# A change to a kernel

A Trainium2 kernel in Tile for eight cores. Each change is traced through the code before it is run; then its result is given, and at the end why.

## The inputs

From the reference program:

~~~python
D_MODEL = 1024
BATCH = 1
SEQ = 512
DEPTH = 1
D_MIX = D_MODEL
MLSTM_WIDTH = D_MIX // 2
MLSTM_HEADS = 4
MLSTM_HEAD_DIM = MLSTM_WIDTH // MLSTM_HEADS
MLSTM_CHUNK = 64
CONV_WIDTH = 4
POOL_WIDTH = D_MIX - MLSTM_WIDTH
POOL_WINDOWS = (2, 4, 8, 16)
POOL_GROUPS = len(POOL_WINDOWS)
POOL_GROUP_DIM = POOL_WIDTH // POOL_GROUPS
N_IN = 4 * MLSTM_WIDTH + 2 * MLSTM_HEADS + POOL_WIDTH
N_EXPERTS = 32
TOP_K = 4
D_FF = D_MODEL
SWIGLU_LIMIT = 7.0
SWIGLU_ALPHA = 1.702
EXPERT_BLOCK = 128
EPS = 1e-5
kernel_name = "hybrid_mlstm_pool_moe_block"
_drawn_inputs = setup_float32
def setup_float32(seed: int = 0) -> dict:
    key = jax.random.key(0)
    ks = jax.random.split(key, 20)
    f32 = jnp.float32
    L_, D, E, F, H = DEPTH, D_MODEL, N_EXPERTS, D_FF, MLSTM_HEADS
    nrm = lambda k, shape, s: jax.random.normal(k, shape, f32) * s
    x = jax.random.normal(ks[0], (BATCH, SEQ, D), f32)
    norm1_g = 1.0 + nrm(ks[1], (L_, D), 0.02)
    w_in = nrm(ks[2], (L_, D, N_IN), D ** -0.5)
    ig_b = nrm(ks[3], (L_, H), 0.1)
    fg_b = jnp.broadcast_to(jnp.linspace(3.0, 6.0, H, dtype=f32), (L_, H)) + nrm(ks[4], (L_, H), 0.1)
    conv_w = nrm(ks[5], (L_, CONV_WIDTH, 2 * MLSTM_WIDTH), CONV_WIDTH ** -0.5)
    head_norm_g = 1.0 + nrm(ks[6], (L_, MLSTM_WIDTH), 0.02)
    pool_w = nrm(ks[7], (L_, POOL_GROUPS, POOL_GROUP_DIM, POOL_GROUP_DIM), POOL_GROUP_DIM ** -0.5)
    pool_scale = 1.0 + nrm(ks[8], (L_, POOL_WIDTH), 0.02)
    w_out = nrm(ks[9], (L_, D_MIX, D), D_MIX ** -0.5)
    norm2_g = 1.0 + nrm(ks[10], (L_, D), 0.02)
    w_router = nrm(ks[11], (L_, D, E), D ** -0.5)
    b_router = nrm(ks[12], (L_, E), 0.01)
    w_gate = nrm(ks[13], (L_, E, D, F), D ** -0.5)
    b_gate = nrm(ks[14], (L_, E, F), 0.01)
    w_up = nrm(ks[15], (L_, E, D, F), D ** -0.5)
    b_up = nrm(ks[16], (L_, E, F), 0.01)
    w_down = nrm(ks[17], (L_, E, F, D), F ** -0.5)
    b_down = nrm(ks[18], (L_, E, D), 0.01)
    normf_g = 1.0 + nrm(ks[19], (D,), 0.02)
    return {"x": x, "norm1_g": norm1_g, "w_in": w_in, "ig_b": ig_b, "fg_b": fg_b,
            "conv_w": conv_w, "head_norm_g": head_norm_g, "pool_w": pool_w,
            "pool_scale": pool_scale, "w_out": w_out, "norm2_g": norm2_g,
            "w_router": w_router, "b_router": b_router, "w_gate": w_gate,
            "b_gate": b_gate, "w_up": w_up, "b_up": b_up, "w_down": w_down,
            "b_down": b_down, "normf_g": normf_g}
def setup_float32(seed=0):
    import zlib
    import numpy as np
    out = dict(_drawn_inputs(seed))
    spreads = {}
    factors = {'ig_b': 64.0,
     'head_norm_g': 2.67,
     'b_router': 2.748,
     'b_gate': 25.351,
     'b_up': 26.509,
     'b_down': 24.212,
     'normf_g': 22.781,
     'pool_scale': 2.836}
    for name, (base, spread) in spreads.items():
        noise = np.random.default_rng([zlib.crc32(name.encode()), seed]).standard_normal(out[name].shape)
        drawn = base * np.exp(spread * noise) if base else spread * noise
        out[name] = __import__('jax').numpy.asarray(drawn.astype(out[name].dtype))
    for name, factor in factors.items():
        out[name] = (out[name] * factor).astype(out[name].dtype)
    return out
def setup_inputs():
    return {k: jnp.asarray(v).astype(jnp.bfloat16) for k, v in setup_float32(0).items()}
~~~

## The kernel

This version passes the check below. Parts that the changes do not touch are left out, as marked.

~~~python
import numpy as np
import ml_dtypes
from concourse import bass, mybir
from concourse import replica_groups as groups
F32 = mybir.dt.float32
BF = mybir.dt.bfloat16
ALU = mybir.AluOpType
ACT = mybir.ActivationFunctionType
GROUP = [list(range(8))]
EPS = 1e-5
CAP = 128
WINDOWS = (2, 4, 8, 16)
def input_shard_spec():
    e8 = ("core_a", "core_b", "hbm")
    h4 = ("core_a", "core_b")
    return {
        "ig_b": (None, h4), "fg_b": (None, h4), "head_norm_g": (None, h4),
        "pool_w": (None, h4, None, None), "pool_scale": (None, h4),
        "w_gate": (None, e8, None, None), "b_gate": (None, e8, None),
        "w_up": (None, e8, None, None), "b_up": (None, e8, None),
        "w_down": (None, e8, None, None),
    }
def _tables():
    i = np.arange(128)
    ident = np.eye(128, dtype=np.float32)
    upper = (i[:, None] <= i[None, :]).astype(np.float32)
    pair = ((i[:, None] % 64) == (i[None, :] % 64)).astype(np.float32)
# ... lines 28 to 48 left out
def kernel(tc, ins, outs):
    nc = tc.nc
    ve, sc, pe, gp, sp = nc.vector, nc.scalar, nc.tensor, nc.gpsimd, nc.sync
# ... lines 52 to 58 left out
    pid = sp.partition_id()
# ... lines 60 to 65 left out
    with ExitStack() as top:
        cp = top.enter_context(tc.sbuf_pool(name="const", bufs=1))
        wp = top.enter_context(tc.sbuf_pool(name="wexp", bufs=8))
        pp = top.enter_context(tc.psum_pool(name="ps", bufs=8))
        def bank(name):
            return pp.tile([128, 512], F32, name=name, tag="ps")
        def bank16(name):
            return pp.tile([128, 1024], BF, name=name, tag="ps")
        c32 = cp.tile([128, 640], F32, name="c32")
        c16 = cp.tile([128, 640], BF, name="c16")
        ones16 = cp.tile([128, 128], BF, name="ones16")
        ident, upper, pair, ones32, maskneg = (c32[:, k * 128:(k + 1) * 128] for k in range(5))
        ident16, upper16, pair16, ustrict, iota = (c16[:, k * 128:(k + 1) * 128] for k in range(5))
        vecs = cp.tile([128, 96], F32, name="vecs")
# ... lines 80 to 83 left out
        core = cp.tile([128, 2], F32, name="core")
        igb = cp.tile([128, 1], BF, name="igb")
        fgb = cp.tile([128, 1], BF, name="fgb")
        mhalf = cp.tile([128, 4], F32, name="mhalf")
        x2b = cp.tile([128, 512], F32, name="x2b")
        gfrow = cp.tile([128, 512], BF, name="gfrow")
        gall = cp.tile([128, 8, 32], BF, name="gall")
        h2all = cp.tile([128, 8, 512], BF, name="h2all")
        junkw = cp.tile([128, 512], BF, name="junkw")
# ... lines 93 to 96 left out
        dummy = cp.tile([1, 1], F32, name="dummy")
# ... lines 98 to 101 left out
        xh = wp.tile([128, 8, 1024], BF, name="xh", tag="w")
        x_sb = xh[:, 0:4, :]
        hT = xh[:, 4:8, :].rearrange("p a (b t) -> p (a b) t", b=2)
        stage = mp.tile([18, 128], BF, name="stage")
        stage2 = mp.tile([64, 128], BF, name="stage2")
        gst = mp.tile([8, 128], BF, name="gst")
        sp.dma_start(out=c16[:, 0:128], in_=b16d[:, 0:128])
        sp.dma_start(out=x_sb[:, 0, :], in_=x[0:128, :])
        sp.dma_start(out=gst[:], in_=ins["norm1_g"][0].rearrange("(k p) -> k p", p=128))
# ... lines 111 to 113 left out
        w_vu = mp.tile([128, 8, 258], BF, name="w_vu")
        w_q = mp.tile([128, 8, 128], BF, name="w_q")
        w_k = mp.tile([128, 8, 128], BF, name="w_k")
        w_o = mp.tile([128, 8, 128], BF, name="w_o")
        wg8 = mp.tile([128, 8, 8], BF, name="wg8")
        w_inr = w_in.rearrange("(k p) c -> p k c", p=128)
        sp.dma_start(out=wg8[:], in_=w_inr[:, :, 2048:2056])
        sp.dma_start(out=w_vu[:, :, 0:128], in_=w_inr[:, :, bass.ds(h * 128 + 1024, 128)])
        sp.dma_start(out=w_vu[:, :, 128:256], in_=w_inr[:, :, bass.ds(h * 128 + 2056, 128)])
        sp.dma_start(out=c16[:, 128:640], in_=b16d[:, 128:640])
        sp.dma_start(out=w_k[:], in_=w_inr[:, :, bass.ds(h * 128 + 512, 128)])
        sp.dma_start(out=w_q[:], in_=w_inr[:, :, bass.ds(h * 128, 128)])
        sp.dma_start(out=igb[:], in_=ins["ig_b"][:, :].to_broadcast([128, 1]))
        sp.dma_start(out=fgb[:], in_=ins["fg_b"][:, :].to_broadcast([128, 1]))
        sp.dma_start(out=stage[8:12, :], in_=ins["conv_w"][0][:, bass.ds(h * 128, 128)])
        sp.dma_start(out=stage[12:16, :], in_=ins["conv_w"][0][:, bass.ds(h * 128 + 512, 128)])
        sp.dma_start(out=stage[16:17, :], in_=ins["head_norm_g"][:, :])
        sp.dma_start(out=stage[17:18, :], in_=ins["pool_scale"][:, :])
        sp.dma_start(out=w_o[:], in_=w_inr[:, :, bass.ds(h * 128 + 1536, 128)])
        sp.dma_start(out=core[:], in_=cored[bass.ds(pid, 1), :, :].rearrange("o p c -> (o p) c"))
        bpool = mp.tile([128, 512], BF, name="bpool")
        sp.dma_start(out=bpool[:], in_=poold[bass.ds(h, 1), :, :].rearrange("o p c -> (o p) c"))
        poolw = mp.tile([128, 128], BF, name="poolw")
        sp.dma_start(out=poolw[:], in_=ins["pool_w"][0, 0])
        w_out = wp.tile([128, 8, 1024], BF, name="w_out", tag="w")
# ... lines 139 to 143 left out
        x_mine = mp.tile([128, 512], BF, name="x_mine")
        g2row = mp.tile([128, 512], BF, name="g2row")
        wr16 = mp.tile([128, 8, 32], BF, name="wr16")
        brow = mp.tile([128, 32], BF, name="brow")
        bdn = mp.tile([32, 1024], BF, name="bdn")
        def later(d):
            tc.add_manual_dep(d.ins, norm_done.ins.name, mybir.DependencyInfo(
                mybir.DependencyClass.Sync, mybir.DependencyReason.DATA), reason="norm scale first")
        def small_loads():
            for hf in range(2):
                cols = slice(hf * 512, hf * 512 + 512)
                rows = slice(hf * 64, hf * 64 + 64)
                later(gp.dma_start(out=x_mine[rows, :], in_=x[bass.ds(pid_g64, 64), cols]))
                later(gp.dma_start(out=g2row[rows, :], in_=ins["norm2_g"][0:1, cols].to_broadcast([64, 512])))
                later(gp.dma_start(out=gfrow[rows, :], in_=ins["normf_g"][cols].unsqueeze(0).to_broadcast([64, 512])))
            later(gp.dma_start(out=wr16[:], in_=ins["w_router"][0].rearrange("(k p) e -> p k e", p=128)))
            later(gp.dma_start(out=brow[:], in_=ins["b_router"][:, :].to_broadcast([128, 32])))
            later(gp.dma_start(out=stage2[0:32, :], in_=ins["b_gate"][0].rearrange("e (k p) -> (e k) p", p=128)))
            later(gp.dma_start(out=stage2[32:64, :], in_=ins["b_up"][0].rearrange("e (k p) -> (e k) p", p=128)))
            later(gp.dma_start(out=bdn[:], in_=ins["b_down"][0]))
        W = {}
        stream = []
        def stream_load(dst, src, ahead=4):
            d = sp.dma_start(out=dst, in_=src)
            if len(stream) >= ahead:
                tc.add_manual_dep(d.ins, stream[-ahead].ins.name, mybir.DependencyInfo(
                    mybir.DependencyClass.Sync, mybir.DependencyReason.DATA), reason="few loads in flight")
            stream.append(d)
        for e in range(4):
            for step, nm in enumerate(("w_gate", "w_up", "w_down")):
                t = wp.tile([128, 8, 1024], BF, name=f"{nm}{e}", tag="w")
# ... lines 175 to 183 left out
                else:
                    for q in range(2):
                        for k in range(0, 8, 4):
                            for f in range(2):
                                cs = slice(f * 512 + q * 256, f * 512 + q * 256 + 256)
                                stream_load(t[:, k:k + 4, cs], src[:, k:k + 4, cs])
        pe_order = ExitStack()
        pe_order.enter_context(tc.manual_schedule(engines={mybir.EngineType.PE}))
        gp.tensor_copy(c32[:, 0:384], c16[:, 0:384])
        gp.tensor_scalar(maskneg, upper16, -1.0, 1e30, ALU.add, ALU.mult)
        def warm(n):
            wps = bank("warm")
            for _ in range(n):
                pe.matmul(wps[:], junkw[:, 0:128], junkw[:], start=True, stop=True)
        ss = mp.tile([128, 4], F32, name="ss")
        rs = mp.tile([128, 4], F32, name="rs")
        for tt in range(4):
            tps = bank16("tps")
            for k in range(8):
                pe.transpose(tps[:, k * 128:(k + 1) * 128], x_sb[:, tt, k * 128:(k + 1) * 128], ident16)
            if tt == 0:
                vps = bank16("vps")
                pe.transpose(vps[:, 0:8], gst[:], ident16[0:8, 0:8])
                ve.tensor_copy(vecs[:, 0:8], vps[:, 0:8])
            ve.tensor_tensor(hT[:, :, tt * 128:(tt + 1) * 128], tps[:].rearrange("p (k t) -> p k t", k=8),
                             g1.unsqueeze(2).to_broadcast([128, 8, 128]), ALU.mult)
            junk = mp2.tile([128, 1024], BF, name="junk", tag="th")
            sc.activation(junk[:], x_sb[:, tt, :], ACT.Square, accum_out=ss[:, tt:tt + 1])
            gp.tensor_scalar(ss[:, tt:tt + 1], ss[:, tt:tt + 1], 1.0 / 1024, EPS, ALU.mult, ALU.add)
            norm_done = gp.tensor_tensor(rs[:, tt:tt + 1], ss[:, tt:tt + 1], mhalf[:, 0:1], ALU.pow)
        warm(6)
        ve.tensor_copy(w_vu[:, :, 256:257], wg8[:, :, bass.ds(h_v, 1)])
        ve.tensor_copy(w_vu[:, :, 257:258], wg8[:, :, bass.ds(h_v + 4, 1)])
        vu = mp.tile([128, 4, 260], BF, name="vu")
        gz = mp.tile([128, 2, 4], F32, name="gz")
# ... lines 219 to 230 left out
        rb = mp.tile([128, 512], F32, name="rb")
        vps1 = bank16("vps1")
        pe.transpose(vps1[:, 0:18], stage[:], ident16[0:18, 0:18])
        ve.tensor_copy(vecs[:, 8:18], vps1[:, 8:18])
        def proj(w, name):
            ps = bank(name)
            for k in range(8):
                pe.matmul(ps[:], w[:, k, :], hT[:, k, :], start=k == 0, stop=k == 7)
            return ps
        diag = mp.tile([128, 2, 4, 128], BF, name="diag")
        for n, tap in ((1, ck), (0, cq)):
            for j in range(4):
                ve.tensor_scalar(diag[:, n, j, :], ident16, tap[:, j:j + 1], None, ALU.mult)
        pres = {}
        for n, w in ((1, w_k), (0, w_q)):
            pres[n] = mp.tile([128, 515], BF, name=f"pre{n}")
            gp.memset(pres[n][:, 0:3], 0.0)
        zi = mp.tile([128, 4], F32, name="zi")
        nf = mp.tile([128, 4], F32, name="nf")
        nfb = mp.tile([128, 1], F32, name="nfb")
        gp.tensor_scalar(nfb[:], fgb[:], -1.0, None, ALU.mult)
        sc.activation(nf[:], gz[:, 1, :], ACT.Softplus, bias=nfb[:], scale=-1.0)
        ve.tensor_scalar(zi[:], gz[:, 0, :], igb[:], None, ALU.add)
        sc.copy(rb[:], rbp[:])
        for tt in range(4):
            sc.activation(vu[:, tt, :].rearrange("p (a c) -> p a c", a=2)[:, :, 0:128],
                          vups[tt][:, 0:256].rearrange("p (a c) -> p a c", a=2), ACT.Copy, scale=rs[:, tt:tt + 1])
        small_loads()
        kps = proj(w_k, "kps")
# ... lines 260 to 262 left out
        bps = bank("bps")
        pe.matmul(bps[:, 0:4], upper, nf[:], start=True, stop=False)
        for t0 in range(3):
            pe.matmul(bps[:, t0 + 1:4], ones32, nf[:, t0:t0 + 1].to_broadcast([128, 3 - t0]), start=False, stop=t0 == 2)
        b_sb = mp.tile([128, 4], F32, name="b_sb")
        a_sb = mp.tile([128, 4], F32, name="a_sb")
        ve.tensor_tensor(a_sb[:], zi[:], bps[:, 0:4], ALU.add)
        ve.tensor_copy(b_sb[:], bps[:, 0:4])
        aps = bank("aps")
        pe.transpose(aps[0:4, 0:128], a_sb[:], ident)
        mrow = mp.tile([4, 128], F32, name="mrow")
        negrow = mp.tile([4, 128], F32, name="negrow")
        gp.memset(negrow[:], -1e30)
        ve.tensor_tensor_scan(mrow[:], aps[0:4, 0:128], negrow[:], -1e30, ALU.max, ALU.max)
        def conv(n, s_name):
            cps = bank("cps")
            for j in range(4):
                pe.matmul(cps[:], diag[:, n, j, :], pres[n][:, j:j + 512], start=j == 0, stop=j == 3)
            th = mp2.tile([128, 512], F32, name="th")
            sc.activation(th[:], cps[:], ACT.Tanh, scale=0.5)
            s = mp.tile([128, 512], BF, name=s_name)
            ve.scalar_tensor_tensor(s[:], th[:], 1.0, cps[:], ALU.add, ALU.mult)
            return s
        ks = conv(1, "ks")
# ... lines 287 to 291 left out
        carry = mp.tile([128, 4], F32, name="carry")
# ... lines 293 to 295 left out
        mb = mp.tile([128, 512], F32, name="mb")
        for tt in range(4):
            ve.tensor_scalar(mb[:, tt * 128:(tt + 1) * 128], mbp[:, tt * 128:(tt + 1) * 128], carry[:, tt:tt + 1], None, ALU.max)
        emm = mp.tile([128, 4], F32, name="emm")
        leps = mp.tile([128, 1], F32, name="leps")
        gp.memset(leps[:], float(np.log(EPS)))
        ve.tensor_tensor(emm[:], mcol[:, 0:4], carry[:], ALU.max)
        ve.tensor_tensor(emm[:], emm[:], b_sb[:], ALU.subtract)
        qs = conv(0, "qs")
        sc.activation(emm[:], emm[:], ACT.Exp, bias=leps[:], scale=-2.0)
        ops = proj(w_o, "ops")
        kscale = 0.25 * 128 ** -0.5
        sb = []
        for st in range(4):
            n = 512 - 128 * st
            em = mp2.tile([128, 512], F32, name="em")
            dm = mp2.tile([128, 128], F32, name="dm")
            ve.tensor_tensor(dm[:], maskneg, mb[:, st * 128:(st + 1) * 128], ALU.subtract)
            sc.activation(em[:, 0:128], dm[:], ACT.Exp, bias=a_sb[:, st:st + 1])
            if n > 128:
                sc.activation(em[:, 128:n], mb[:, (st + 1) * 128:512], ACT.Exp, bias=a_sb[:, st:st + 1], scale=-1.0)
            sps = bank("sps")
            pe.matmul(sps[:, 0:n], ks[:, st * 128:(st + 1) * 128], qs[:, st * 128:512], start=True, stop=True)
            s = mp.tile([128, n], BF, name=f"sb{st}")
            ve.scalar_tensor_tensor(s[:], sps[:, 0:n], kscale, em[:, 0:n], ALU.mult, ALU.mult)
            sb.append(s)
        og = mp.tile([128, 512], F32, name="og")
        ve.tensor_tensor(og[:], ops[:], rb[:], ALU.mult)
        sc.activation(og[:], og[:], ACT.Tanh, scale=0.5)
        hg = mp.tile([128, 1], F32, name="hg")
        ve.tensor_scalar(hg[:], hng, core[:, 1:2], 0.5, ALU.mult, ALU.mult)
        gp.tensor_scalar(og[:], og[:], 1.0, hg[:], ALU.add, ALU.mult)
        plp = bank("plp")
        for tt in range(4):
            sl = plp[:, tt * 128:(tt + 1) * 128]
            if tt == 0:
                pe.matmul(sl, vu[:, 0, 130:258], bpool[:, 256:384], start=True, stop=False)
                pe.matmul(sl, vu[:, 0, 130:258], bpool[:, 384:512], start=False, stop=True)
            else:
                pe.matmul(sl, vu[:, tt, 130:258], bpool[:, 0:128], start=True, stop=False)
                pe.matmul(sl, vu[:, tt - 1, 130:258], bpool[:, 128:256], start=False, stop=True)
        pooled = mp.tile([128, 512], BF, name="pooled")
        sc.copy(pooled[:], plp[:])
        psj = mp.tile([128, 1], F32, name="psj")
        ve.tensor_scalar(psj[:], psc, core[:, 0:1], None, ALU.mult)
        ypj = mp.tile([128, 512], F32, name="ypj")
        mxp = bank("mxp")
        pe.matmul(mxp[:], poolw[:], pooled[:], start=True, stop=True)
        sc.activation(ypj[:], mxp[:], ACT.Copy, scale=psj[:])
        stats = mp.tile([128, 4, 6], F32, name="stats")
        aggr = mp.tile([128, 4, 2], F32, name="aggr")
        dd = mp.tile([128, 4], F32, name="dd")
        tvar = mp.tile([128, 4], F32, name="tvar")
        nums = []
        for pr in range(2):
# ... lines 351 to 356 left out
            nums.append(nps)
            c2 = slice(pr * 2, pr * 2 + 2)
            sc.activation(dd[:, c2], nps[:].rearrange("p (i c) -> p i c", i=2)[:, :, 128], ACT.Square, scale=EPS ** 0.5)
            for i in range(2):
                tt = pr * 2 + i
# ... lines 362 to 365 left out
            for i in range(2):
                tt = pr * 2 + i
                ve.scalar_tensor_tensor(tvar[:, tt:tt + 1], dd[:, tt:tt + 1], emm[:, tt:tt + 1], aggr[:, tt, 1:2],
                                        ALU.max, ALU.add)
            gp.tensor_tensor(tvar[:, c2], tvar[:, c2], mhalf[:, 0:2], ALU.pow)
        nb = mp.tile([128, 4], F32, name="nb")
        ysrc = cp.tile([128, 8, 64], BF, name="ysrc")
        ytmp = mp2.tile([128, 512], F32, name="ytmp", tag="th")
        yps = bank16("yps")
        ysf = ysrc[:].rearrange("p s t -> p (s t)")
        for pr in range(2):
            c2 = slice(pr * 2, pr * 2 + 2)
            ve.scalar_tensor_tensor(nb[:, pr * 2 + 1:pr * 2 + 2], aggr[:, pr * 2 + 1, 0:1], -1.0,
                                    tvar[:, pr * 2 + 1:pr * 2 + 2], ALU.mult, ALU.mult)
            for i in range(2):
                tt = pr * 2 + i
                yn = mp2.tile([128, 128], BF, name="yn", bufs=4)
# ... lines 383 to 385 left out
                else:
                    sc.activation(yn[:], src, ACT.Identity, bias=nb[:, tt:tt + 1], scale=tvar[:, tt:tt + 1])
                pe.transpose(yps[:, tt * 128:(tt + 1) * 128], yn[:], ident16)
            hs = slice(pr * 256, pr * 256 + 256)
            ve.tensor_tensor(ytmp[:, hs], yps[:, hs], og[:, hs], ALU.mult)
            ve.tensor_tensor(ysf[:, hs], ytmp[:, hs], ypj[:, hs], ALU.add)
        yT = cp.tile([128, 8, 64], BF, name="yT")
        with tc.collective(replica_groups=GROUP, shared_outs=[yT[:]], sems=1) as cc:
            inc = cc.remote_dma_broadcast_einops(yT[:], ysrc[:], remote_sem=cc.sems[0], rearrange="R p S f -> S p R f")
            cc.wait_inc(cc.sems[0], inc, acquire=[yT[:]])
        xps = bank("xps")
        pe.matmul(xps[:], ident16, x_mine[:], start=True, stop=False)
        vps2 = bank16("vps2")
        pe.transpose(vps2[:, 0:64], stage2[:], ident16[0:64, 0:64])
        ve.tensor_copy(vecs[:, 26:90], vps2[:, 0:64])
        warm(8)
        for r in range(8):
            for hf in range(2):
                pe.matmul(xps[hf * 64:hf * 64 + 64, :], yT[:, r, :], w_out[:, r, hf * 512:hf * 512 + 512],
                          start=False, stop=r == 7)
        junk2 = mp2.tile([128, 512], BF, name="junk2", tag="th")
        ss2 = mp.tile([128, 2], F32, name="ss2")
        xg = mp.tile([128, 512], F32, name="xg")
        xhi = mp.tile([128, 512], BF, name="xhi")
        xlo = mp.tile([128, 512], BF, name="xlo")
        ve.tensor_tensor(xhi[:], xps[:], g2row[:], ALU.mult)
        sc.activation(junk2[:], xps[:], ACT.Square, accum_out=ss2[:, 0:1])
        ve.tensor_tensor(xg[:], xps[:], g2row[:], ALU.mult)
        ve.tensor_tensor(xlo[:], xg[:], xhi[:], ALU.subtract)
        pps = bank("pps")
        pe.matmul(pps[:, 0:1], pair, ss2[:, 0:1], start=True, stop=True)
        ve.tensor_scalar(ss2[:, 1:2], pps[:, 0:1], 1.0 / 1024, EPS, ALU.mult, ALU.add)
        r2 = mp.tile([128, 1], F32, name="r2")
        gp.tensor_tensor(r2[:], ss2[:, 1:2], mhalf[:, 0:1], ALU.pow)
        hsrc = cp.tile([128, 512], BF, name="hsrc")
        xT2 = mp.tile([128, 4, 2, 2, 64], BF, name="xT2")
        warm(3)
        for n, src in enumerate((xhi, xlo)):
            tp = bank16("tx")
            for c in range(4):
                pe.transpose(tp[:, c * 128:(c + 1) * 128], src[:, c * 128:(c + 1) * 128], ident16)
            i_ = tp[:, 0:512].rearrange("p (c f t) -> p c f t", c=4, f=2)
            if n == 0:
                ve.tensor_copy(xT2[:, :, :, 0, :], i_)
            else:
                sc.copy(xT2[:, :, :, 1, :], i_)
        sc.activation(hsrc[:], xg[:], ACT.Copy, scale=r2[:])
        pls = bank("pls")
        for k in range(8):
            pe.matmul(pls[:, 0:32], xT2[:, k % 4, k // 4].rearrange("p n t -> p (n t)"), wr16[:, k, :],
                      start=k == 0, stop=k == 7)
        pl = mp.tile([128, 32], F32, name="pl")
        ve.tensor_copy(pl[:], pls[:, 0:32])
        x2 = mp.tile([128, 512], F32, name="x2")
        sc.copy(x2[:], xps[:])
        lps = bank("lps")
        pe.matmul(lps[:, 0:32], pair, pl[:], start=True, stop=True)
        lg = mp.tile([128, 32], F32, name="lg")
        ve.scalar_tensor_tensor(lg[:], lps[:, 0:32], r2[:], brow[:], ALU.mult, ALU.add)
        mx = mp.tile([128, 8], F32, name="mx")
        ve.max(mx[:], lg[:])
        nm = mp.tile([128, 1], F32, name="nm")
        ve.tensor_scalar(nm[:], mx[:, 0:1], -1.0, None, ALU.mult)
        ex = mp.tile([128, 32], F32, name="ex")
        sc.activation(ex[:], lg[:], ACT.Exp, bias=nm[:])
        ge = mp.tile([128, 32], F32, name="ge")
        gs = mp.tile([128, 1], F32, name="gs")
        ve.scalar_tensor_tensor(ge[:], lg[:], mx[:, 3:4], ex[:], ALU.is_ge, ALU.mult, accum_out=gs[:])
        ve.reciprocal(gs[:], gs[:])
        gsrc = cp.tile([128, 32], BF, name="gsrc")
        ve.tensor_scalar(gsrc[:], ge[:], gs[:], None, ALU.mult)
        with tc.collective(replica_groups=GROUP, shared_outs=[gall[:], h2all[:]], sems=2) as cc:
            inc2 = cc.remote_dma_broadcast_einops(h2all[:], hsrc[:], remote_sem=cc.sems[1], repeat="R p f -> S p R f")
            inc = cc.remote_dma_broadcast_einops(gall[:], gsrc[:], remote_sem=cc.sems[0], repeat="R p f -> S p R f")
            cc.wait_inc(cc.sems[0], inc, acquire=[gall[:]])
            cc.wait_inc(cc.sems[1], inc2, acquire=[h2all[:]])
        warm(6)
        gtp = bank16("gtp")
        pe.transpose(gtp[0:32, 0:64], gsrc[0:64, :], ident16[0:64, 0:64])
        gT = mp.tile([32, 64], BF, name="gT")
        ve.tensor_copy(gT[:], gtp[0:32, 0:64])
        dps = bank("dps")
        for hf in range(2):
            pe.matmul(dps[hf * 64:hf * 64 + 64, :], gT[:], bdn[:, hf * 512:hf * 512 + 512], start=True, stop=True)
        ve.tensor_tensor(x2b[:], x2[:], dps[:], ALU.add)
        warm(6)
        mix.close()
        ep = top.enter_context(tc.sbuf_pool(name="moe", bufs=1, reuse_waits="tile"))
        ep2 = top.enter_context(tc.sbuf_pool(name="moe2", bufs=2, reuse_waits="tile"))
        hhs = [ep.tile([128, 8, 128], BF, name=f"hh{i}") for i in range(2)]
        gbuf = ep.tile([128, 8, 128], BF, name="gbuf")
        ubuf = ep.tile([128, 8, 128], BF, name="ubuf")
        tbuf = ep.tile([128, 8, 128], BF, name="tbuf")
        yT = [ep.tile([128, 8, 128], BF, name=f"yt{i}") for i in range(2)]
        for t in (*hhs, gbuf, ubuf, tbuf, *yT):
            gp.memset(t[:], 0.0)
        gm = ep.tile([128, 8, 4], BF, name="gm")
        mk = ep.tile([128, 8, 4], BF, name="mk")
        qp = ep.tile([128, 8, 4], BF, name="qp")
        ve.tensor_scalar(mk[:], gall[:, :, bass.ds(pid_v4, 4)], 0.0, None, ALU.is_gt)
        qps = bank("qps")
        pe.matmul(qps[:, 0:32], ustrict[0:64, :], mk[0:64].rearrange("p r e -> p (r e)"), start=True, stop=False)
        for r in range(7):
            pe.matmul(qps[:, (r + 1) * 4:32], ones16[0:64, :],
                      mk[0:64, r, :].unsqueeze(1).to_broadcast([64, 7 - r, 4]), start=False, stop=r == 6)
        cps_ = bank("cnt")
        for r in range(8):
            pe.matmul(cps_[0:1, 0:4], ones16[0:64, 0:1], mk[0:64, r, :], start=r == 0, stop=r == 7)
        qraw = ep.tile([128, 32], F32, name="qraw")
        sc.copy(qraw[:], qps[:, 0:32])
        cnt = ep.tile([1, 4], mybir.dt.int32, name="cnt")
        ve.tensor_scalar(cnt[:], cps_[0:1, 0:4], 16.0, 128.0, ALU.max, ALU.min)
        ve.scalar_tensor_tensor(qp[:].rearrange("p r e -> p (r e)"), qps[:, 0:32], 1.0,
                                mk[:].rearrange("p r e -> p (r e)"), ALU.add, ALU.mult)
        warm(5)
        ve.tensor_copy(gm[:], gall[:, :, bass.ds(pid_v4, 4)])
        def load_width(eng, kind, e):
            n = nc.values_load(cnt[0:1, e:e + 1], engines=[kind], min_val=16, max_val=128,
                               skip_runtime_bounds_check_because="clamped to 16..128 when it is written")
            row = eng.shape_register(2 * e)
            eng.move_shape([row], [[(1, n)]])
            if eng is pe:
                return row, None
            blk = eng.shape_register(2 * e + 1)
            eng.move_shape([blk], [[(1, n), (128, 4)]])
            return row, blk
        ET = mybir.EngineType
        yes, pts, Ps, xTs, wid = {}, {}, {}, {}, {}
        rsrc = ep.tile([128, 8, 512], BF, name="rsrc")
        rdst = ep.tile([128, 8, 512], BF, name="rdst")
        rsf = rsrc[:].rearrange("p r f -> p (r f)")
        hsrcs = [rsf[:, q * 2048:q * 2048 + 2048].rearrange("p (r f) -> p r f", r=8) for q in range(2)]
        hdt = wp.tile([128, 2, 8, 256], BF, name="hdt", tag="w")
        hdsts = [hdt[:, q] for q in range(2)]
        def combine(es, owners):
            for s in owners:
                cps = bank("comb")
                for n, e in enumerate(es):
                    for hf in range(2):
                        pe.matmul(cps[hf * 64:hf * 64 + 64, :], pts[e][:, s * 64:(s + 1) * 64],
                                  yes[e][:, hf * 512:hf * 512 + 512], start=n == 0, stop=n == len(es) - 1)
                if s % 2 == 0:
                    ve.tensor_copy(rsrc[:, s, :], cps[:])
                else:
                    sc.copy(rsrc[:, s, :], cps[:])
        def gather(e):
            P = ep2.tile([128, 8, 128], BF, name="P")
            ve.tensor_tensor(P[:], iota.unsqueeze(1).to_broadcast([128, 8, 128]),
                             qp[:, :, e:e + 1].to_broadcast([128, 8, 128]), ALU.is_equal)
            wa = load_width(sc, ET.Activation, e)
            wv = load_width(ve, ET.DVE, e)
            pa, pb = bank("pa"), bank("pb")
            for c in range(4):
                cs = slice(c * 128, c * 128 + 128)
                for r in range(8):
                    pe.matmul(pa[:, cs], h2all[0:64, r, cs], P[0:64, r, :], start=r == 0, stop=r == 7)
                    pe.matmul(pb[:, cs], h2all[64:128, r, cs], P[64:128, r, :], start=r == 0, stop=r == 7)
            wid[e] = (load_width(pe, ET.PE, e)[0], wa, wv)
            xT = ep2.tile([128, 8, 128], BF, name="xT")
            ve.tensor_copy(xT[:, 0:4, :].shape_from_register(wv[1]),
                           pa[:].rearrange("p (k c) -> p k c", k=4).shape_from_register(wv[1]))
            sc.activation(xT[:, 4:8, :].shape_from_register(wa[1]),
                          pb[:].rearrange("p (k c) -> p k c", k=4).shape_from_register(wa[1]), ACT.Copy)
            Ps[e], xTs[e] = P, xT
        def wide(ps, wname, e, rhs):
            w = wid[e][0]
            for f in range(4):
                F = ps[1] * 4 + f
                for k in range(8):
                    pe.matmul(ps[0][:, f * 128:(f + 1) * 128].shape_from_register(w),
                              W[wname, e][:, k, F * 128:(F + 1) * 128],
                              rhs[:, k, :].shape_from_register(w), start=k == 0, stop=k == 7)
        def ffn_gate(e):
            xT = xTs[e]
            w, wa, wv = wid[e]
            for b in range(2):
                blk = slice(b * 4, b * 4 + 4)
                gps = bank("gps")
                wide((gps, b), "w_gate", e, xT)
                for f in range(4):
                    F = b * 4 + f
# ... lines 567 to 570 left out
                sc.activation(tbuf[:, blk, :].shape_from_register(wa[1]), gbuf[:, blk, :].shape_from_register(wa[1]),
                              ACT.Tanh, scale=0.851)
                ve.scalar_tensor_tensor(gbuf[:, blk, :], tbuf[:, blk, :], 1.0, gbuf[:, blk, :], ALU.add, ALU.mult)
        def ffn_up(e):
            xT, hh = xTs[e], hhs[e % 2]
            w, wa, wv = wid[e]
            for b in range(2):
                blk = slice(b * 4, b * 4 + 4)
                ups = bank("ups")
                wide((ups, b), "w_up", e, xT)
                for f in range(4):
                    F = b * 4 + f
# ... lines 583 to 585 left out
                ve.tensor_scalar(ubuf[:, blk, :], ubuf[:, blk, :], 7.0, -7.0, ALU.min, ALU.max)
                ve.scalar_tensor_tensor(hh[:, blk, :], ubuf[:, blk, :], 1.0, gbuf[:, blk, :], ALU.add, ALU.mult)
        def scatter_setup(e):
            P = Ps[e]
            gcp = bank("gcp")
            for r in range(8):
                pe.matmul(gcp[:, 0:1], P[0:64, r, :], gm[0:64, r, e:e + 1], start=r == 0, stop=r == 7)
            gc = ep2.tile([128, 1], F32, name="gc")
            ve.tensor_scalar(gc[:], gcp[:, 0:1], 0.5, None, ALU.mult)
            ptp = bank16("ptp")
            for r in range(8):
                pe.transpose(ptp[:, r * 64:(r + 1) * 64], P[0:64, r, :], ident16[0:64, 0:64])
            pt = ep.tile([128, 512], BF, name=f"pt{e}")
            sc.copy(pt[:], ptp[:, 0:512])
            pts[e] = pt
            return gc
        def down(e, gc):
            w, wa, wv = wid[e]
            t = yT[e % 2]
            for b in range(2):
                yps = bank("yps")
                wide((yps, b), "w_down", e, hhs[e % 2])
                src = yps[:].rearrange("p (k c) -> p k c", k=4)
                if b == 0:
                    ve.tensor_copy(t[:, 0:4, :].shape_from_register(wv[1]), src.shape_from_register(wv[1]))
                else:
                    sc.activation(t[:, 4:8, :].shape_from_register(wa[1]), src.shape_from_register(wa[1]), ACT.Copy)
            return t
        def rows(e, t, gc):
            y = ep.tile([128, 1024], BF, name=f"y{e}")
            tp = bank16("ytp")
            for F in range(8):
                pe.transpose(tp[:, F * 128:(F + 1) * 128], t[:, F, :], ident16)
            ve.tensor_scalar(y[:, 0:512], tp[:, 0:512], gc[:], None, ALU.mult)
            sc.activation(y[:, 512:1024], tp[:, 512:1024], ACT.Copy, scale=gc[:])
            yes[e] = y
        def down_half(e, q):
            w, wa, wv = wid[e]
            yps = bank("yq")
# ... lines 625 to 633 left out
            else:
                sc.activation(t.shape_from_register(wa[1]), src.shape_from_register(wa[1]), ACT.Copy)
        def rows_half(e, gc, q):
            yq = ep.tile([128, 2, 256], BF, name=f"yq{q}")
            tp = bank16("ytq")
            for i in range(4):
                pe.transpose(tp[:, i * 128:(i + 1) * 128], yT[e % 2][:, q * 4 + i, :], ident16)
            ve.tensor_scalar(yq[:, 0, :], tp[:, 0:256], gc[:], None, ALU.mult)
            sc.activation(yq[:, 1, :], tp[:, 256:512], ACT.Copy, scale=gc[:])
            return yq
        def combine_half(e, yq, q):
            for s2 in range(4):
                cps = bank("combh")
                for i in range(2):
                    s = s2 * 2 + i
                    for hf in range(2):
                        pe.matmul(cps[hf * 64:hf * 64 + 64, i * 256:i * 256 + 256], pts[e][:, s * 64:(s + 1) * 64],
                                  yq[:, hf, :], start=True, stop=True)
                dst = hsrcs[q][:, s2 * 2:s2 * 2 + 2, :].rearrange("p s f -> p (s f)")
                if s2 % 2 == 0:
                    ve.tensor_copy(dst, cps[:])
                else:
                    sc.copy(dst, cps[:])
        def overflow():
            n = nc.values_load(most[0:1, 0:1], min_val=0, max_val=512,
                               skip_runtime_bounds_check_because="a count of 512 tokens")
            with tc.If(n > CAP, preferred_fallthrough_block=False):
                qn = ep.tile([128, 8, 4], F32, name="qn")
                qnf = qn[:].rearrange("p r e -> p (r e)")
                ve.scalar_tensor_tensor(qnf, qraw[:], 1.0, mk[:].rearrange("p r e -> p (r e)"), ALU.add, ALU.mult)
                P, xT, hh, pt, y, gc = Ps[3], xTs[3], hhs[0], pts[0], yes[0], gcs
                wt = [wp.tile([128, 8, 1024], BF, name=f"wo{i}", tag="w") for i in range(3)]
                ov = wp.tile([128, 2, 8, 512], BF, name="ov", tag="w")
                osum, odst = ov[:, 0], ov[:, 1]
                gp.memset(osum, 0.0)
                with tc.For_i(1, (n + (CAP - 1)) // CAP, 1):
                    ve.tensor_scalar(qnf, qnf, float(-CAP), None, ALU.add)
                    for e in range(4):
                        for t, nm in zip(wt, ("w_gate", "w_up", "w_down")):
# ... lines 673 to 680 left out
                        for r in range(8):
                            pe.transpose(ptp[:, r * 64:(r + 1) * 64], P[0:64, r, :], ident16[0:64, 0:64])
                        sc.copy(pt[:], ptp[:, 0:512])
                        for half in range(2):
                            pa = bank("opa")
                            rw = slice(half * 64, half * 64 + 64)
                            for c in range(4):
                                cs = slice(c * 128, c * 128 + 128)
                                for r in range(8):
                                    pe.matmul(pa[:, cs], h2all[rw, r, cs], P[rw, r, :], start=r == 0, stop=r == 7)
                            ve.tensor_copy(xT[:, half * 4:half * 4 + 4, :], pa[:].rearrange("p (k c) -> p k c", k=4))
                        for b in range(2):
                            blk = slice(b * 4, b * 4 + 4)
                            for w, t, bias in ((wt[0], gbuf, bg_all), (wt[1], ubuf, bu_all)):
                                ps = bank("ogu")
                                for f in range(4):
                                    F = b * 4 + f
# ... lines 698 to 700 left out
                                for f in range(4):
                                    F = b * 4 + f
                                    sc.activation(t[:, F, :], ps[:, f * 128:(f + 1) * 128], ACT.Identity,
                                                  bias=bias[:, e * 8 + F:e * 8 + F + 1])
                            ve.tensor_scalar(gbuf[:, blk, :], gbuf[:, blk, :], 7.0, None, ALU.min)
                            sc.activation(tbuf[:, blk, :], gbuf[:, blk, :], ACT.Tanh, scale=0.851)
                            ve.scalar_tensor_tensor(gbuf[:, blk, :], tbuf[:, blk, :], 1.0, gbuf[:, blk, :],
                                                    ALU.add, ALU.mult)
                            ve.tensor_scalar(ubuf[:, blk, :], ubuf[:, blk, :], 7.0, -7.0, ALU.min, ALU.max)
                            ve.scalar_tensor_tensor(hh[:, blk, :], ubuf[:, blk, :], 1.0, gbuf[:, blk, :],
                                                    ALU.add, ALU.mult)
                        for b in range(2):
                            ps = bank("oy")
                            for k in range(8):
                                pe.matmul(ps[:], hh[:, k, :], wt[2][:, k, b * 512:b * 512 + 512],
                                          start=k == 0, stop=k == 7)
                            ve.tensor_scalar(y[:, b * 512:b * 512 + 512], ps[:], gc[:], None, ALU.mult)
                        for s in range(8):
                            ps = bank("oc")
                            for hf in range(2):
                                pe.matmul(ps[hf * 64:hf * 64 + 64, :], pt[:, s * 64:(s + 1) * 64],
                                          y[:, hf * 512:hf * 512 + 512], start=True, stop=True)
                            ve.tensor_tensor(osum[:, s, :], osum[:, s, :], ps[:], ALU.add)
                with tc.collective(replica_groups=GROUP, shared_outs=[odst], sems=1) as cc:
                    inc = cc.remote_dma_broadcast_einops(odst, osum, remote_sem=cc.sems[0],
                                                         rearrange="R p S f -> S p R f")
                    cc.wait_inc(cc.sems[0], inc, acquire=[odst])
                for r in range(8):
                    ve.tensor_tensor(fin[:], fin[:], odst[:, r, :], ALU.add)
                for q in range(2):
                    cs = slice(q * 256, q * 256 + 256)
                    sc.activation(junk3[:, cs], fin[:, cs], ACT.Square, accum_out=ss3[:, q:q + 1])
                ve.tensor_tensor(fg[:], fin[:], gfrow[:], ALU.mult)
                finish(osum, osrc[:], to_all, gp, gp)
        gcs = ep.tile([128, 1], F32, name="gcs")
        gather(0)
        mall = ep.tile([128, 8, 32], BF, name="mall")
        most = ep.tile([1, 2], mybir.dt.int32, name="most")
        ve.tensor_scalar(mall[:], gall[:], 0.0, None, ALU.is_gt)
        mps = bank("most")
        for r in range(8):
            pe.matmul(mps[0:1, 0:32], ones16[0:64, 0:1], mall[0:64, r, :], start=r == 0, stop=r == 7)
        ve.reduce_max(most[:, 0:1], mps[0:1, 0:32], axis=mybir.AxisListType.X)
        pend = None
        for e in range(3):
            ffn_gate(e)
            ffn_up(e)
            if pend is not None:
                rows(*pend)
            gc = scatter_setup(e)
            gather(e + 1)
            pend = (e, down(e, gc), gc)
        gc = scatter_setup(3)
        rows(*pend)
        with tc.collective(replica_groups=GROUP, shared_outs=[rdst[:], *hdsts], sems=3) as cc:
            incs = []
            def send(dst, src):
                sem = cc.sems[len(incs)]
                incs.append((sem, cc.remote_dma_broadcast_einops(dst, src, remote_sem=sem,
                                                                 rearrange="R p S f -> S p R f"), dst))
            combine((0, 1, 2), range(4))
            ffn_gate(3)
            ffn_up(3)
            combine((0, 1, 2), range(4, 8))
            send(rdst[:], rsrc[:])
            for q in range(2):
                down_half(3, q)
            yqs = [rows_half(3, gc, q) for q in range(2)]
            for q in range(2):
                combine_half(3, yqs[q], q)
                send(hdsts[q], hsrcs[q])
            for sem, inc, dst in incs:
                cc.wait_inc(sem, inc, acquire=[dst])
        fpss = [bank("fpsa"), bank("fpsb")]
        for q in range(2):
            for r in range(8):
                pe.matmul(fpss[q][:, 0:256], ident16, rdst[:, r, q * 256:q * 256 + 256], start=r == 0, stop=False)
        fin = ep.tile([128, 512], F32, name="fin")
        fg = ep.tile([128, 512], F32, name="fg")
        junk3 = ep.tile([128, 512], BF, name="junk3")
        ss3 = ep.tile([128, 4], F32, name="ss3")
        for q in range(2):
            cs = slice(q * 256, q * 256 + 256)
            for r in range(8):
                pe.matmul(fpss[q][:, 0:256], ident16, hdsts[q][:, r, :], start=False, stop=r == 7)
            ve.tensor_tensor(fin[:, cs], fpss[q][:, 0:256], x2b[:, cs], ALU.add)
            sc.activation(junk3[:, cs], fin[:, cs], ACT.Square, accum_out=ss3[:, q:q + 1])
            ve.tensor_tensor(fg[:, cs], fin[:, cs], gfrow[:, cs], ALU.mult)
        def to_all(dst):
            with tc.collective(replica_groups=GROUP, shared_outs=[dst], sems=1) as cc:
                inc = cc.remote_dma_broadcast_einops(dst, osrc[:], remote_sem=cc.sems[0], repeat="R p f -> S p R f")
                cc.wait_inc(cc.sems[0], inc, acquire=[dst])
        def to_first(dst):
            with tc.collective(replica_groups=GROUP, shared_outs=[dst], sems=1) as cc:
                for arm in tc.SwitchCoreId([mybir.EngineType.Pool], n=128):
                    chip = arm.logical - arm.logical % 8
                    phys = [groups.logical_to_physical_core_id(chip + r, arm.pa.node_id) for r in range(8)]
                    masks = [groups.get_dma_mask_from_physical(phys[r], phys[0]) for r in range(8)]
                    me = arm.logical % 8
                    if me:
                        to = groups.PhysicalAddress.from_phys(phys[0], node_id=arm.pa.node_id)
                        cc.remote_dma(dst[:, me, :], dst[:, 0, :], remote_sem=cc.sems[0], pid=to.pnc,
                                      routing_id=to.rid, dma_engine_mask=masks[me])
                    else:
                        cc.wait_entry_barrier(synchronizes=[])
                        cc.wait_inc(cc.sems[0], sum(bin(m).count("1") for m in masks[1:]), acquire=[dst])
        def finish(dst, osrc, gather, q0, q1):
            pps2 = bank("pps2")
            for q in range(2):
                pe.matmul(pps2[:, 0:1], pair, ss3[:, q:q + 1], start=q == 0, stop=q == 1)
            ve.tensor_scalar(ss3[:, 2:3], pps2[:, 0:1], 1.0 / 1024, EPS, ALU.mult, ALU.add)
            gp.tensor_tensor(r3[:], ss3[:, 2:3], mhalf[:, 0:1], ALU.pow)
            ve.tensor_scalar(osrc[:, 0:256], fg[:, 0:256], r3[:], None, ALU.mult)
            sc.activation(osrc[:, 256:512], fg[:, 256:512], ACT.Copy, scale=r3[:])
            gather(dst)
            q0.dma_start(out=outv[0], in_=dst[0:64])
            q1.dma_start(out=outv[1], in_=dst[64:128])
        r3 = ep.tile([128, 1], F32, name="r3")
        osrc = ep.tile([128, 512], BF, name="osrc")
        outv = out.rearrange("(r t) (f d) -> f t r d", t=64, f=2)
        finish(rdst[:], rdst[:, 0, :], to_first, sp, sc)
        overflow()
        pe_order.close()
~~~

## The check

Each version is built for the chip and then run in the instruction-level simulator with its race detector on. The run must end, and the outputs must be finite and agree with the reference within bounds. A version can fail by a data race, a semaphore race, a deadlock, NaN or inf, wrong values, a read of memory that it has not written, or a refusal by the build. The simulator fills memory that was never written with NaN and refuses most reads of bytes that still belong to an earlier tile. Tile gives a tile its slot at its first write; tiles of one tag take their slots in the order in which the code first writes them, while other ready work may be reordered; a deadlock over slots is found when the kernel is built.

## Change 1, to the kernel above

~~~diff
--- before.py
+++ after.py
@@ -752,7 +752,9 @@
             pend = (e, down(e, gc), gc)
         gc = scatter_setup(3)
         rows(*pend)
-        with tc.collective(replica_groups=GROUP, shared_outs=[rdst[:], *hdsts], sems=3) as cc:
+        ofin = wp.tile([128, 8, 512], BF, name="ofin", tag="w")
+        gp.memset(ofin[:, 1:8, :], 0.0)
+        with tc.collective(replica_groups=GROUP, shared_outs=[rdst[:], *hdsts, ofin[:]], sems=4) as cc:
             incs = []
             def send(dst, src):
                 sem = cc.sems[len(incs)]
@@ -771,27 +773,8 @@
                 send(hdsts[q], hsrcs[q])
             for sem, inc, dst in incs:
                 cc.wait_inc(sem, inc, acquire=[dst])
-        fpss = [bank("fpsa"), bank("fpsb")]
-        for q in range(2):
-            for r in range(8):
-                pe.matmul(fpss[q][:, 0:256], ident16, rdst[:, r, q * 256:q * 256 + 256], start=r == 0, stop=False)
-        fin = ep.tile([128, 512], F32, name="fin")
-        fg = ep.tile([128, 512], F32, name="fg")
-        junk3 = ep.tile([128, 512], BF, name="junk3")
-        ss3 = ep.tile([128, 4], F32, name="ss3")
-        for q in range(2):
-            cs = slice(q * 256, q * 256 + 256)
-            for r in range(8):
-                pe.matmul(fpss[q][:, 0:256], ident16, hdsts[q][:, r, :], start=False, stop=r == 7)
-            ve.tensor_tensor(fin[:, cs], fpss[q][:, 0:256], x2b[:, cs], ALU.add)
-            sc.activation(junk3[:, cs], fin[:, cs], ACT.Square, accum_out=ss3[:, q:q + 1])
-            ve.tensor_tensor(fg[:, cs], fin[:, cs], gfrow[:, cs], ALU.mult)
-        def to_all(dst):
-            with tc.collective(replica_groups=GROUP, shared_outs=[dst], sems=1) as cc:
-                inc = cc.remote_dma_broadcast_einops(dst, osrc[:], remote_sem=cc.sems[0], repeat="R p f -> S p R f")
-                cc.wait_inc(cc.sems[0], inc, acquire=[dst])
-        def to_first(dst):
-            with tc.collective(replica_groups=GROUP, shared_outs=[dst], sems=1) as cc:
+            def to_first(dst):
+                sem = cc.sems[3]
                 for arm in tc.SwitchCoreId([mybir.EngineType.Pool], n=128):
                     chip = arm.logical - arm.logical % 8
                     phys = [groups.logical_to_physical_core_id(chip + r, arm.pa.node_id) for r in range(8)]
@@ -799,25 +782,43 @@
                     me = arm.logical % 8
                     if me:
                         to = groups.PhysicalAddress.from_phys(phys[0], node_id=arm.pa.node_id)
-                        cc.remote_dma(dst[:, me, :], dst[:, 0, :], remote_sem=cc.sems[0], pid=to.pnc,
+                        cc.remote_dma(dst[:, me, :], dst[:, 0, :], remote_sem=sem, pid=to.pnc,
                                       routing_id=to.rid, dma_engine_mask=masks[me])
                     else:
-                        cc.wait_entry_barrier(synchronizes=[])
-                        cc.wait_inc(cc.sems[0], sum(bin(m).count("1") for m in masks[1:]), acquire=[dst])
-        def finish(dst, osrc, gather, q0, q1):
-            pps2 = bank("pps2")
+                        cc.wait_inc(sem, sum(bin(m).count("1") for m in masks[1:]), acquire=[dst])
+            fpss = [bank("fpsa"), bank("fpsb")]
             for q in range(2):
-                pe.matmul(pps2[:, 0:1], pair, ss3[:, q:q + 1], start=q == 0, stop=q == 1)
-            ve.tensor_scalar(ss3[:, 2:3], pps2[:, 0:1], 1.0 / 1024, EPS, ALU.mult, ALU.add)
-            gp.tensor_tensor(r3[:], ss3[:, 2:3], mhalf[:, 0:1], ALU.pow)
-            ve.tensor_scalar(osrc[:, 0:256], fg[:, 0:256], r3[:], None, ALU.mult)
-            sc.activation(osrc[:, 256:512], fg[:, 256:512], ACT.Copy, scale=r3[:])
-            gather(dst)
-            q0.dma_start(out=outv[0], in_=dst[0:64])
-            q1.dma_start(out=outv[1], in_=dst[64:128])
-        r3 = ep.tile([128, 1], F32, name="r3")
+                for r in range(8):
+                    pe.matmul(fpss[q][:, 0:256], ident16, rdst[:, r, q * 256:q * 256 + 256], start=r == 0, stop=False)
+            fin = ep.tile([128, 512], F32, name="fin")
+            fg = ep.tile([128, 512], F32, name="fg")
+            junk3 = ep.tile([128, 512], BF, name="junk3")
+            ss3 = ep.tile([128, 4], F32, name="ss3")
+            for q in range(2):
+                cs = slice(q * 256, q * 256 + 256)
+                for r in range(8):
+                    pe.matmul(fpss[q][:, 0:256], ident16, hdsts[q][:, r, :], start=False, stop=r == 7)
+                ve.tensor_tensor(fin[:, cs], fpss[q][:, 0:256], x2b[:, cs], ALU.add)
+                sc.activation(junk3[:, cs], fin[:, cs], ACT.Square, accum_out=ss3[:, q:q + 1])
+                ve.tensor_tensor(fg[:, cs], fin[:, cs], gfrow[:, cs], ALU.mult)
+            r3 = ep.tile([128, 1], F32, name="r3")
+            outv = out.rearrange("(r t) (f d) -> f t r d", t=64, f=2)
+            def finish(dst, osrc, gather, q0, q1):
+                pps2 = bank("pps2")
+                for q in range(2):
+                    pe.matmul(pps2[:, 0:1], pair, ss3[:, q:q + 1], start=q == 0, stop=q == 1)
+                ve.tensor_scalar(ss3[:, 2:3], pps2[:, 0:1], 1.0 / 1024, EPS, ALU.mult, ALU.add)
+                gp.tensor_tensor(r3[:], ss3[:, 2:3], mhalf[:, 0:1], ALU.pow)
+                ve.tensor_scalar(osrc[:, 0:256], fg[:, 0:256], r3[:], None, ALU.mult)
+                sc.activation(osrc[:, 256:512], fg[:, 256:512], ACT.Copy, scale=r3[:])
+                gather(dst)
+                q0.dma_start(out=outv[0], in_=dst[0:64])
+                q1.dma_start(out=outv[1], in_=dst[64:128])
+            finish(ofin[:], ofin[:, 0, :], to_first, sp, sc)
         osrc = ep.tile([128, 512], BF, name="osrc")
-        outv = out.rearrange("(r t) (f d) -> f t r d", t=64, f=2)
-        finish(rdst[:], rdst[:, 0, :], to_first, sp, sc)
+        def to_all(dst):
+            with tc.collective(replica_groups=GROUP, shared_outs=[dst], sems=1) as cc:
+                inc = cc.remote_dma_broadcast_einops(dst, osrc[:], remote_sem=cc.sems[0], repeat="R p f -> S p R f")
+                cc.wait_inc(cc.sems[0], inc, acquire=[dst])
         overflow()
         pe_order.close()
~~~

### Trace

1. The diff, hunk by hunk.
 - Hunk 1: a new tile `ofin` `[128, 8, 512]` BF in pool `wp`, tag `"w"` (8 slots). `gp.memset(ofin[:, 1:8, :], 0.0)` is added, and the combine collective gains `ofin[:]` in `shared_outs` and goes from `sems=3` to `sems=4`.
 - Hunk 2: the final sums, `fin`, `fg`, `junk3`, `ss3` and `fpss` move inside the `with`. `to_first` loses its own collective, uses `cc.sems[3]`, and loses `cc.wait_entry_barrier(synchronizes=[])`.
 - Hunk 3: `finish`, `r3` and `outv` move inside the `with`. The call becomes `finish(ofin[:], ofin[:, 0, :], to_first, sp, sc)`, replacing `rdst`. `to_all` and `osrc` are now defined after the block.

2. Slots of tag `"w"`. First writes run: `xh`, `w_out`, then twelve weight tiles (experts 0 to 3), then `ofin` and `hdt`. That is 2 + 12 + 2 = 16 tiles over 8 slots. Tiles 1 to 8 are `xh`, `w_out`, gate0, up0, down0, gate1, up1, down1. Tiles 9 to 14 are experts 2 and 3, so they take six of the released slots, and `ofin` and `hdt` need the seventh and eighth release. The last reader among the first eight is `down(1, gc)` in the trip e = 1 of `for e in range(3)`, which precedes `scatter_setup(3)` and the memset. It makes no difference whether `ofin` or `hdt` is written first: both slots come free before the collective starts, and neither release waits for anything inside it.

3. Size. `ofin` takes 8 × 512 × 2 = 8192 bytes per partition; a slot is 8 × 1024 × 2 = 16384. The pool's reservation does not grow.

4. Overflow's slots. It asks for `wo0` to `wo2` and `ov`, four more. The live eight are then the experts 2 and 3 tiles, `hdt` and `ofin`. Expert 2's three tiles and gate3 had their last matmul before the final sums, so four slots are free even without `ofin`'s. Part of overflow is left out; the printed allocations ask for only these four. No cycle appears.

5. Who writes `ofin` before it is read? The reads are `dst[:, 0, :]` as the remote source and the two output loads of `dst[0:64]` and `dst[64:128]`. Block 0 is filled by `ve.tensor_scalar(osrc[:, 0:256], ...)` and `sc.activation(osrc[:, 256:512], ...)`: 512 columns in all. Blocks 1 to 7 hold zeros from the memset, on every core. On cores 1 to 7 nobody sends to them, and their output DMAs would otherwise have met unwritten bytes; the memset covers exactly those 7 blocks. Before the change `rdst` held received data there. NaN from this source is excluded.

6. Can a remote block land on core 0 before core 0's memset, which would then wipe it? The memset is traced before the `with`, and `ofin[:]` is in that collective's `shared_outs`, so core 0's readiness covers the tile. There is also a data chain. A sender's `osrc` depends on `ss3`, which depends on `fin`, which adds all eight `hdsts[q][:, r, :]`, including core 0's block. Core 0 issues those sends within the collective, after its readiness. So the memset is ordered ahead of any arrival.

7. The removed `cc.wait_entry_barrier(synchronizes=[])`. In the old `to_first`, core 0's arm sent nothing in that collective, so only the explicit call took the barrier there. Now core 0 has already run `send(rdst[:], rsrc[:])` and two `send(hdsts[q], hsrcs[q])` in the same collective, before the switch. A send writes into peers' `rdst` and therefore has to follow their readiness. The barrier is still consumed on core 0, and the later `cc.remote_dma` on cores 1 to 7 comes after three sends of their own. The suspicion fails on the `send` lines.

8. Semaphores. `send` picks `cc.sems[len(incs)]`: 0, 1, 2. `to_first` takes `cc.sems[3]`, and `sems=4` allots it. Its only increments come from cores 1 to 7, and core 0 waits for `sum(bin(m).count("1") for m in masks[1:])`, the same engine counts as before. No other increment can meet that wait, and waits 0 to 2 keep their own `inc`. On cores 1 to 7 `sems[3]` stays at zero with no wait on it. `to_all` and overflow open their own collectives with a local `cc`, so the name read by `to_first` is the outer one, still open at the call.

9. Is the old second barrier needed for anything else? It kept a fast core from writing core 0's `rdst` while core 0 was still reading `rdst` for the sum. The new destination is `ofin`, which no matmul reads. Core 0's own accesses to it are the memset that step 6 orders ahead of any arrival, block 0 locally, blocks 1 to 7 by arrival, and the output DMAs after `acquire=[dst]`. A core 0 that is late in its sum loses nothing when an early block arrives.

10. Is the send's source ordered? `cc.remote_dma(dst[:, me, :], dst[:, 0, :], ...)` reads what VectorE and ScalarE wrote moments before, now inside the collective. `rsrc` has the same shape: `combine` for owners 4 to 7 writes it inside the block and `send` reads it, with edges drawn from the tile's accesses. One point differs: block 0 belongs to a tile listed in `shared_outs` and is written locally before any `acquire` of it. The printed lines hold no earlier case of that. Peers write only `dst[:, me, :]` with me from 1 to 7, so block 0 is byte-disjoint from every arrival and no race arises. Whether the builder objects to such a local write cannot be read from these lines.

11. Waits on Pool. The loop `for sem, inc, dst in incs` still precedes the sums, so `rdst` and `hdsts` are acquired before PE reads them. The Pool `pow` for `r3` comes next, then the switch. PE's order is fixed by the manual schedule: `fpss` q = 0 eight, q = 1 eight, then eight and eight with `hdsts`, then `pps2`, as in the old order. Core 0 waits for senders, and senders wait only for the three broadcasts, which are already issued. There is no circular wait.

12. PSUM. `fpss` takes two tiles and `pps2` one, all of tag `"ps"` with 8 slots, in the old order. Each `fpss` group has `start` at r = 0 of `rdst` and `stop` at r = 7 of `hdsts`, in separate banks. The `pps2` group is 2 matmuls in one column. Values are unchanged.

13. Names for overflow: `finish`, `to_all`, `outv`, `osrc`, `fin`, `fg`, `ss3`, `junk3` and `r3` are all bound before `overflow()` is called, since a `with` makes no scope. `osrc` is still allocated before the call. The `osrc[:]` that `finish(osum, osrc[:], to_all, gp, gp)` fills is the one `to_all` sends.

14. Operands. A Pool memset on SBUF BF is legal, and `dst` slices are SBUF with the shapes they had in `rdst`. The output rows `dst[0:64]` are `[64, 8, 512]`, matching `outv[0]`.

15. Weighing. No certain fault was found. The riskiest new access is the remote write into core 0's `ofin[:, me, :]` without a barrier of its own. It is closed by `shared_outs=[rdst[:], *hdsts, ofin[:]]` together with the dependence of `osrc` on core 0's broadcast. The remaining doubt is the local write to a shared output inside its collective, which a builder check could dislike. The forecast is a pass.

Verdict before the run: it passes the check (chance of passing: 71 in 100).

### Result

The version passed the check.

## Why change 1 passed

A near version read memory that it had not written, or went out of bounds:

~~~text
concourse.bass_interp.WorkerFailure: Worker process crashed during simulation: 2 (exit code 1), 3 (exit code 1), 4 (exit code 1), 5 (exit code 1), 6 (exit code 1), 7 (exit code 1), 8 (exit code 1)
Worker 2 raised RuntimeError: Attempt to read data for sbuf tensor ofin_2065 (id: 160) accessed memory that's potentially conflicting with
- w_down1_231 (line 174, id: 42)
(The other workers' errors are in this exception's `raised`, and on stderr.)
~~~

From that version to this one:

~~~diff
--- before.py
+++ after.py
@@ -754,4 +754,5 @@
         rows(*pend)
         ofin = wp.tile([128, 8, 512], BF, name="ofin", tag="w")
+        gp.memset(ofin[:, 1:8, :], 0.0)
         with tc.collective(replica_groups=GROUP, shared_outs=[rdst[:], *hdsts, ofin[:]], sems=4) as cc:
             incs = []
~~~

On cores 1 to 7 nobody sends into `ofin`: `cc.remote_dma(dst[:, me, :], dst[:, 0, :], ...)` runs there toward core 0, and only block 0 is filled locally by `finish`. Yet `q0.dma_start(out=outv[0], in_=dst[0:64])` and its twin read all eight blocks on every core. `gp.memset(ofin[:, 1:8, :], 0.0)` gives blocks 1 to 7 a writer.

The near version lacks that line. Workers 2 to 8 crashed, and worker 2's message says a read of `ofin` met memory conflicting with `w_down1`, the eighth tile of tag `"w"`. That matches the slot `ofin` inherits. Worker 1 is not listed; likely it is core 0, which receives those seven blocks. The read concerned is likely an output DMA; the message does not name the instruction.

The rule comes from the check: most reads of bytes that still belong to an earlier tile are refused, and this one was. In the older code `rdst` had been filled by the combine broadcast on every core, so the same DMAs read written bytes.

The zeros cannot overwrite arrivals. The memset precedes the collective whose `shared_outs` holds `ofin[:]`, and each sender's sum needs core 0's `hdsts` block.

On a chip. No chip run of this version is shown, and a pass in the simulator leaves that open.

The trace in hindsight. Step 5 decided it: blocks 1 to 7 have no writer on seven cores except the memset. Step 2's slot count (16 tiles over 8, the eighth release being `w_down1`) agrees with the message.

Step 8 is false in "stays at zero with no wait on it": the join pads the other arms up to core 0's total, and the output DMAs after the join wait for the largest total over the arms. Step 11 is false in "Waits on Pool": by default `cc.wait_inc` only declares a count, executes nothing and holds no engine. It is the later accesses to the acquired `rdst`, `hdsts` and `ofin` that wait, so the step's conclusion that PE's reads come after the arrivals still holds.

Step 7's "The barrier is still consumed on core 0" and step 10's doubt about the builder rested on unprinted behaviour. The pass settles for the checker that the local write to block 0 is accepted and that the removed entry barrier is not missed. Step 4 leaned on the partly printed overflow; whether the run entered it is not shown.

To carry over. When a gather to one core gets a fresh destination tile in place of a reused, already filled one, check on the other cores who writes each block that the common output DMAs still read there.
